# A change to a kernel

A Trainium2 kernel in raw Bass. Each change is traced through the code before it is run; then its result is given, and at the end why.

## The inputs

From the reference program:

~~~python
D_MODEL = 1024
BATCH = 1
SEQ = 256
DEPTH = 2
GRID_W = 64
CTX_LEN = 256
EPS = 1e-6
M_HEADS = 4
M_DH = D_MODEL // M_HEADS
M_WIDTH = M_HEADS * M_DH
M_CHUNK = 128
A_HEADS = 8
A_DH = D_MODEL // (2 * A_HEADS)
A_WIDTH = A_HEADS * 2 * A_DH
Q_BLOCK = 128
ROPE_BASE = 10000.0
H_WIDTH = D_MODEL
H_EMB = 33
H_FFN = 64
H_DECAY_MIN_PCT = 0.3
H_DECAY_MAX_PCT = 1.5
SHORT_CONV = 3
N_EXPERTS = 32
N_GROUPS = 4
TOPK_GROUPS = 1
TOP_K = 2
D_EXPERT = 512
MOE_BLOCK = 128
IN_SPLITS = (M_WIDTH, M_WIDTH, M_WIDTH, M_WIDTH, 4 * M_HEADS,
             A_WIDTH, A_WIDTH, A_WIDTH,
             H_WIDTH, H_WIDTH, H_WIDTH,
             3 * D_MODEL)
D_IN = sum(IN_SPLITS)
kernel_name = 'hybrid_mlstm_diffattn_hyena_moe_dit'
~~~

The reference program's inputs, by name, type and shape:

~~~text
x: float32 [1, 256, 1024]
c: float32 [1, 1024]
ctx: float32 [1, 256, 1024]
c_ctx: float32 [1024]
mod_w: float32 [2, 1024, 6144]
mod_b: float32 [2, 6144]
norm1_g: float32 [2, 1024]
norm2_g: float32 [2, 1024]
w_in: float32 [2, 1024, 13328]
merge_b: float32 [2, 3072]
m_conv_w: float32 [2, 3, 2048]
m_conv_b: float32 [2, 2048]
m_gate_b: float32 [2, 16]
m_norm_g: float32 [2, 256]
a_qnorm_g: float32 [2, 64]
a_knorm_g: float32 [2, 64]
a_lambda: float32 [2, 4, 64]
a_subln_g: float32 [2, 128]
h_conv_w: float32 [2, 3, 3072]
h_conv_b: float32 [2, 3072]
h_ffn_w1: float32 [2, 33, 64]
h_ffn_b1: float32 [2, 64]
h_ffn_w2: float32 [2, 64, 64]
h_ffn_b2: float32 [2, 64]
h_ffn_w3: float32 [2, 64, 2048]
h_freq: float32 [2, 64]
h_decay: float32 [2, 2048]
h_bias: float32 [2, 1024]
w_br_m: float32 [2, 1024, 1024]
w_br_a: float32 [2, 1024, 1024]
w_br_h: float32 [2, 1024, 1024]
w_out: float32 [2, 1024, 1024]
router_w: float32 [1024, 32]
router_b: float32 [32]
e_w1: float32 [2, 32, 1024, 512]
e_w3: float32 [2, 32, 1024, 512]
e_w2: float32 [2, 32, 512, 1024]
~~~

## The kernel

This version passes the check below. Parts that the changes do not touch are left out, as marked.

~~~python
import math
from contextlib import ExitStack, contextmanager
import numpy as np
import concourse.bass as bass
from concourse import mybir
P = 128
D = 1024
KC = D // P
SEQ = 256
NTOK = 2 * SEQ
DEPTH = 2
EPS = 1e-6
M_HEADS, M_DH = 4, 256
A_HEADS, A_DH = 8, 64
N_EXP, N_GRP, D_EXP, TOP_K = 32, 4, 512, 2
# ... lines 16 to 18 left out
SLOT = 128
# ... lines 20 to 57 left out
    def hand_over(self, sp, i, sem):
        sp.wait_ge(self.sems[i], self.counts[i])
        sp.sem_inc(sem, 16)
# ... lines 61 to 82 left out
        self.A = A
LEFT, PARITY = [], [0]
@contextmanager
def stage(nc, *names):
    PARITY[0] = 1 - PARITY[0]
    sems = [nc.alloc_semaphore(f"{name}_{PARITY[0]}") for name in names]
    yield sems
    for s in LEFT:
        nc.release_semaphore(s)
    LEFT[:] = sems
# ... lines 93 to 98 left out
def accumulate(pe, out, lhs, rhs, n):
    for k in range(n):
        last = pe.matmul(out, lhs(k), rhs(k), start=(k == 0), stop=(k == n - 1))
    return last
# ... lines 103 to 109 left out
def split_accumulate(pe, out, lhs, rhs, n, before=None):
# ... lines 111 to 116 left out
        last = pe.matmul(out, l_hi, r_lo, start=False, stop=(k == n - 1))
# ... lines 118 to 144 left out
    t0, ns = spans(l)
# ... lines 146 to 148 left out
    w_hi, w_lo = gate_weights(K, branch, s)
# ... lines 150 to 152 left out
        last = pe.matmul(out, w_hi[:, k, :], K.Hlo[:, k, t0:], start=False, stop=(k == KC - 1))
# ... lines 154 to 178 left out
    for dst, src in filter_consts(K, 0)[:4]:
        K.first.issue(sp, 9, dst, src)
    for dst, src in ((K.cols, K.A["d_cols"]), (K.modb, K.A["d_modb"])):
# ... lines 182 to 185 left out
    for dst, src in filter_consts(K, 0)[4:]:
# ... lines 187 to 193 left out
    for dst, src in constants:
        K.first.issue(sp, 6, dst, src)
def filter_consts(K, l):
    A = K.A
# ... lines 198 to 202 left out
    first = l == 0
# ... lines 204 to 210 left out
        zT, w1, w2, neg_t, w3, delta, _ = (dst for dst, _ in filter_consts(K, l))
# ... lines 212 to 225 left out
        cT, th = (K.f(kib, KC * 2).rearrange("p (k s) -> p k s", s=2) for kib in (163, 163.25))
# ... lines 227 to 229 left out
        K.mix_ahead = following = Ahead(nc, f"hyena{l}")
# ... lines 231 to 454 left out
    t0, ns = spans(l)
    nt = ns * SEQ
# ... lines 457 to 462 left out
        K.merge_ahead = ahead = Ahead(nc, f"merge{l}2")
# ... lines 464 to 480 left out
        back = K.ps[:, 6, 0:nt]
# ... lines 482 to 503 left out
            def turn(u, s):
                pe.wait_ge(z_ready, u + 1)
                pe.wait_ge(z_copied, u)
                for q in range(2 * ns):
                    last = pe.transpose(turned[:, q * P:q * P + P], z[s][:, q * P:q * P + P], K.ident)
                last.then_inc(z_turned, 1)
# ... lines 510 to 525 left out
            def step(u, s, first=False):
                project(u + 1, 1 - s, 0, None if first else u - 1)
                if not first:
                    synthesise(u - 1)
                project(u + 1, 1 - s, 1, u)
                turn(u, s)
                project(u + 1, 1 - s, 2, u)
                analyse(u)
# ... lines 534 to 581 left out
            def step(u, s, first=False, weights=True):
                if not first:
                    descale(u - 1)
                for j in range(3):
                    if j == 2:
                        copy_z(u)
                    centre(u + 1, 1 - s, j)
                    if weights:
                        weight(u + 2, s, j)
# ... lines 591 to 650 left out
            def step(u, s, first=False, weights=True):
                ch = Chain(v, chain, 3 if first else u * CHAIN + 2)
                if not first:
                    output(ch, u - 1, 1 - s)
                for j in range(3):
                    convolve(ch, u + 1, 1 - s, j)
                    if weights:
                        weight(u + 2, s, j)
                if not weights:
                    split_ahead(v, K, 2, ahead, 0)
                mix(ch, u, s)
                assert first or ch.n == CHAIN, ch.n
# ... lines 663 to 677 left out
def stage_merge(nc, K, l, branch, first):
    t0, ns = spans(l)
    nt = ns * SEQ
    order = {2: 0, 1: 1, 0: 2}[branch]
    with stage(nc, "tile_in0", "tile_in1", "cond_in", "cond_tanh", "cond_ready", "mod_in0", "mod_in1", "modulated", "mod_step", "first_rounded", "gate_split", "w_rounded", "w_split", "y_rounded", "y_split", "projected", "tanh_done", "gated",
# ... lines 683 to 688 left out
        K.mix_ahead = following = Ahead(nc, f"mix{l}{branch}")
# ... lines 690 to 694 left out
        GW = [gate_weights(K, branch, s) for s in range(2)]
# ... lines 696 to 698 left out
        th = [K.f((104 if branch else 194) + 2 * s, nt) for s in range(2)]
        bank = lambda s, j: gate_bank(branch, s) + j
# ... lines 701 to 899 left out
def stage_out(nc, K, l):
    t0, ns = spans(l)
    nt = ns * SEQ
    with stage(nc, "tile_in0", "tile_in1", "projected", "added", "squared", "summed", "w_rounded", "w_split", "y_rounded",
               "y_split") as (tile_in0, tile_in1, projected, added, squared, summed, w_rounded, w_split, y_rounded,
# ... lines 905 to 908 left out
        W = [halves(K, 168, 176, KC * 256, KC), halves(K, 88, 96, KC * 256, KC)]
# ... lines 910 to 988 left out
def stage_attention(nc, K, l):
    t0, ns = spans(l)
    nt = ns * SEQ
# ... lines 992 to 994 left out
    names = ("consts_in", "tile_in0", "tile_in1", "lam_step", "lam_sum", "q_projected", "k_projected", "v_projected",
             "squared", "v_copied", "summed", "rooted", "normed", "rotated", "roped", "scored", "maxed", "exped",
             "weighted", "turned", "copied", "mixed", "o_squared", "o_summed", "o_rooted", "unit_out", "chain", "acts",
             "q_split", "zeroed", "root_logs", "o_logs", "w_rounded", "w_split", "vt_copied", "v_turned")
    with stage(nc, *names) as (consts_in, tile_in0, tile_in1, lam_step, lam_sum, q_projected, k_projected, v_projected,
# ... lines 1000 to 1004 left out
        K.merge_ahead = ahead = Ahead(nc, f"merge{l}1")
        values_ahead = K.mix_ahead
        W = [halves(K, 160 + 8 * j, 164 + 8 * j, KC * P, KC) for j in range(3)]
# ... lines 1008 to 1089 left out
            def turn(u, n):
                pe.wait_ge(weighted, u * nq + n + 1)
                pe.wait_ge(copied, u * nq + n)
                for b in range(qtiles[n][1] // P):
                    last = pe.transpose(K.ps[:, 6, b * P:b * P + P], w[n % 2][:, b * P:b * P + P], K.ident)
                last.then_inc(turned, 1)
# ... lines 1096 to 1106 left out
            def step(u, s, first=False, more=True):
                v = (lambda *ks: project_v(u + 1, ks)) if more else (lambda *ks: None)
                q, k = (lambda *ks: project(u + 1, 0, ks, q_projected), lambda *ks: project(u + 1, 1, ks, k_projected)) if more else (
                    lambda *ks: None, lambda *ks: None)
                sums(u)
                if not first:
                    o_sums(u - 1)
                v(0, 1, 2, 3)
                rotate(u, s)
                v(4, 5, 6, 7)
                score(u, s, 0)
                pieces = [lambda: q(0, 1, 2, 3), lambda: q(4, 5, 6, 7), lambda: k(0, 1, 2, 3), lambda: k(4, 5, 6, 7)]
                for n in range(nq):
                    pieces[n]()
                    if not more and n < 2:
                        gate_products(pe, K, l, 1, ahead, 0, range(4 * n, 4 * n + 4))
                    if n == nq - 1:
                        for piece in pieces[nq:]:
                            piece()
                    else:
                        score(u, s, n + 1)
                    turn(u, n)
                    if n == 0 and more:
                        turn_v(u + 1)
                mix(u, s)
# ... lines 1132 to 1251 left out
        def _(v):
# ... lines 1253 to 1278 left out
            def unit(u, s, first=False, then=True, last=False):
# ... lines 1280 to 1286 left out
                for j in range(2):
# ... lines 1288 to 1293 left out
                    else:
                        for c in range(2):
                            part = slice(c * A_DH, c * A_DH + A_DH)
# ... lines 1297 to 1339 left out
def stage_mlstm(nc, K, l):
    t0, ns = spans(l)
    nt = ns * SEQ
# ... lines 1343 to 1348 left out
    with stage(nc, *names) as (raw_in0, raw_in1, w_rounded, w_split, qk_projected, centred, tapped, tanhed, qk_ready, v_projected,
# ... lines 1350 to 1353 left out
        raw_in = [raw_in0, raw_in1]
# ... lines 1355 to 1360 left out
        first = [t0, t0, 0, 0]
        th = K.f(194, NTOK)
        V = K.f(127, 4 * 257).rearrange("p (t d) -> p t d", t=4)
        U = [K.f(105 + 2 * i, NTOK) for i in range(2)]
        W = [K.f(109 + 8 * i, 4 * NTOK).rearrange("p (b t) -> p b t", b=4) for i in range(2)]
        den = K.f(125, 16)
        K.merge_ahead = ahead = Ahead(nc, f"merge{l}0")
        gates_ahead = K.mix_ahead
        sel = K.f(154, 8 * P).rearrange("p (r m) -> p r m", r=8)
        g, mag, low, E_all, A_all, M_all, B_all, zero_all = (K.f(109 + 2 * i, NTOK) for i in range(8))
        B, A, M, E, zero = (a[0:36, :] for a in (B_all, A_all, M_all, E_all, zero_all))
# ... lines 1372 to 1405 left out
        def _(pe):
# ... lines 1407 to 1424 left out
            def project_qk(h):
                for j in range(4):
# ... lines 1427 to 1432 left out
                    w_hi, w_lo = granule(h, j)
# ... lines 1434 to 1448 left out
            def project_o(h):
                for c in range(2):
                    w_hi, w_lo = granule(h, 6 + c)
# ... lines 1452 to 1465 left out
            def mix(h):
                for n, (t, d) in enumerate(outs):
# ... lines 1468 to 1471 left out
                    src = sources(t, d)
                    bank = K.ps[:, 4 + n % 4, 0:257]
                    accumulate(pe, bank, lambda i: W[d][:, src[i], t * P:t * P + P], lambda i: V[:, src[i], :],
                               len(src)).then_inc(summed, 1)
            def turn(h):
                pe.wait_ge(scaled, h * NT + NT)
                pe.wait_ge(tapped, min(h + 2, LAST) * 4 + 2)
                pe.wait_ge(unit_out, 2 * h)
                for c in range(2):
                    for i, t in enumerate(tiles):
                        last = pe.transpose(K.ps[:, turn_bank(h) + c, i * P:i * P + P], K.hs[:, t, h, c * P:c * P + P], K.ident)
                    last.then_inc(turned, 1)
# ... lines 1484 to 1506 left out
        def _(act):
# ... lines 1508 to 1521 left out
            def prepare(h):
                def centre(j):
# ... lines 1524 to 1527 left out
                    act.activation(qk[j][:, j % 2, first[j]:], K.ps[:, j, first[j]:], ACT.Identity,
                                   scale=K.cols[:, l, bass.ds(col, 1)],
# ... lines 1530 to 1553 left out
            def gate(h):
                for c in range(2):
                    act.wait_ge(o_projected, h * 2 + (c + 1))
                    act.activation(K.og[:, h * 2 + c, t0:], K.ps[:, o_bank(h) + c, t0:], ACT.Tanh, scale=0.5).then_inc(o_tanhed, 1)
                    weights_after(h, 5 + c)
                weights_after(h, 7)
# ... lines 1560 to 1615 left out
        def _(v):
# ... lines 1617 to 1654 left out
            def prepare(h, which):
                for j in which:
# ... lines 1657 to 1660 left out
                    src = K.ps[:, j, first[j]:].rearrange("p (s t) -> p s t", s=n)
# ... lines 1662 to 1674 left out
            def scale(h):
# ... lines 1676 to 1678 left out
            def gate(h):
                for c in range(2):
                    v.wait_ge(o_tanhed, h * 2 + (c + 1))
                    og = K.og[:, h * 2 + c, t0:]
                    v.tensor_scalar(og, og, 0.5, 0.5, ALU.mult, ALU.add).then_inc(o_ready, 1)
# ... lines 1684 to 1776 left out
def expert_tiles(K, l, e, s):
    up = lambda kib: K.f(kib, KC * D_EXP).rearrange("p (k f) -> p k f", k=KC)
    down = lambda kib: K.f(kib, 4 * D).rearrange("p (f d) -> p f d", f=4)
    places = (up(104 + 48 * s), up(120 + 48 * s), down(136 + 48 * s))
    return [(dst, K.A[w][l, bass.ds(e, 1)].rearrange("a p (k f) -> p (a k) f", k=k))
            for dst, w, k in zip(places, ("e_w1", "e_w3", "e_w2"), (KC, KC, 4))]
def stage_moe(nc, K, l):
    t0, ns = spans(l)
    nt = ns * SEQ
    T = nt // P
# ... lines 1787 to 1837 stand in the diff
            rstd = K.f(198, NTOK)[:, t0:NTOK]
            h_hi, h_lo = (K.r(kib, T * D).rearrange("p (t d) -> p t d", t=T) for kib in (152, 70))
            oh = K.r(168, T * A).rearrange("p (t n) -> p t n", t=T)
            early_turns, late_turns = [*range(T, 2 * T)][:3] + [*range(T)], [*range(T, 2 * T)][3:]
# ... lines 1842 to 1854 left out
            wsum = K.f(191.75, T)
            cnt, cum, start, nb, cumb, ovr, le = (K.f(192 + 0.125 * i, 32) for i in range(7))
            zero32 = K.f(193, 32)
            eb = K.f(193.25, 8)
# ... lines 1859 to 1867 stand in the diff
            def _(pe):
                keep_busy(pe, K, 3, 7 if ns == 2 else 4)
                pe.wait_ge(consts_in, 16)
                for k in range(KC):
                    pe.wait_ge(normed, (k + 1) * ns)
# ... lines 1873 to 1875 left out
                last.then_inc(logits, 1)
                def turn(n):
                    i, hf = n % T, n // T
                    for c in range(4):
                        k = 4 * hf + c
                        last = pe.transpose(turn_bank(n)[:, c * P:c * P + P], K.H[:, k, t0 + i * P:t0 + i * P + P], K.ident)
                    last.then_inc(h_turned, 1)
                for n in early_turns:
                    if n == 0:
                        pe.wait_ge(exped, 1)
                    turn(n)
                pe.wait_ge(routed, 1)
# ... lines 1888 to 1942 left out
            def _(v):
                ch = Chain(v, chain)
                def do(ins):
                    ch.then(ins)
                    ch.wait()
# ... lines 1948 to 1988 left out
                def rest(n):
                    v.wait_ge(h_copied, turns.index(n) + 1)
                    i, d = place(n)
                    remainder(v, h_lo[:, i, d], turn_bank(n), h_hi[:, i, d]).then_inc(h_split, 1)
                for n in range(T):
                    rest(n)
                v.wait_ge(counted, 1)
                do(v.tensor_copy(cnt, K.ps[:, 3, T * 32:T * 32 + 32]))
                do(v.tensor_tensor_scan(cum, cnt, zero32, 0.0, ALU.add, ALU.add))
                do(v.tensor_tensor(start, cum, cnt, ALU.subtract))
# ... lines 1999 to 2003 left out
                for c in range(A // 512):
                    at = slice(c * 512, c * 512 + 512)
                    for i in range(T):
                        do(v.tensor_scalar(oh[:, i, at], slot_iota[:, at], dest[:, i, 0:1], None, ALU.is_equal))
                        v.scalar_tensor_tensor(out=oh[:, i, at], in0=slot_iota[:, at], scalar=dest[:, i, 1:2], in1=oh[:, i, at].bitcast(F32),
                                               op0=ALU.is_equal, op1=ALU.add).then_inc(onehot, 1)
                    if c == 0:
# ... lines 2011 to 2028 stand in the diff
                v.tensor_scalar(eb[:, 1:2], eb[:, 1:2], float(A), None, ALU.add).then_inc(starts_ready, 1)
                do(v.tensor_copy(ints[:, START:START + 32], start[0:1, :]))
                do(v.tensor_copy(ints[:, OVER_N:OVER_N + 1], cumb[0:1, N_EXP - 1:N_EXP]))
                v.wait_ge(starts_turned, 1)
                do(v.tensor_copy(ints[:, OVER_E:OVER_E + 16], K.ps[0:1, 0, P:P + 16]))
                do(v.tensor_copy(ints[:, OVER_S:OVER_S + 16], K.ps[0:1, 0, 2 * P:2 * P + 16]))
                v.wait_ge(onehot, T * A // 512)
        with nc.Block() as block:
            number = lambda eng: eng.value_load(ints[0:1, OVER_N:OVER_N + 1], min_val=0, max_val=n_over)
            @block.sync
            def _(sp):
                n = number(sp)
                with sp.Fori(0, n_over) as b:
                    with sp.If(n > b):
                        e = sp.value_load(ints[0:1, bass.ds(b + OVER_E, 1)], min_val=0, max_val=N_EXP - 1)
                        for (dst, src), used, landed in zip(expert_tiles(K, l, e, 1), (o_half, o_up, o_down), (o_in1, o_in3, o_in2)):
                            sp.wait_ge(used, b)
                            sp.dma_start(dst, src).then_inc(landed, 16)
            @block.vector
            def _(v):
                n = number(v)
                with v.Fori(0, n_over) as b:
# ... lines 2051 to 2064 stand in the diff
                with pe.Fori(0, n_over) as b:
# ... lines 2066 to 2265 stand in the diff
            rows = K.f(48, 4 * nt).rearrange("p (r t) -> p r t", r=4)
            diag = K.f(56, 4 * nt).rearrange("p (r t n) -> p r t n", r=4, t=T)
            slot_of, w_first, w_second, w_slot = (K.f(64 + 0.25 * n, SC) for n in range(4))
            junk = [K.f(66 - 10 * n, nt) for n in range(2)]
            banks = 6
            @block.sync
            def _(sp):
                if l + 1 < DEPTH:
                    for dst, src in filter_consts(K, l + 1):
                        K.early.issue(sp, 3, dst, src)
            @block.vector
            def _(v):
                for c in range(SC):
                    v.tensor_scalar(slot_of[:, c:c + 1], K.pidx, float(c * P), None, ALU.add).then_inc(slots_ready, 1)
                for r, cols in enumerate((dest[:, :, 0:1], dest[:, :, 1:2], wsel[:, :, 0:1], wsel[:, :, 1:2])):
                    v.tensor_tensor(diag[:, r], K.ident.rearrange("p (a n) -> p a n", a=1).to_broadcast([P, T, P]), cols.to_broadcast([P, T, P]),
                                    ALU.mult).then_inc(diags, 1)
                v.wait_ge(slots_ready, SC)
                v.wait_ge(rows_copied, 4)
                def weigh(c):
                    v.wait_ge(w_ready, c)
                    for j, w in enumerate((w_first, w_second)):
                        v.scalar_tensor_tensor(out=junk[j], in0=rows[:, j, :], scalar=slot_of[:, c:c + 1], in1=rows[:, 2 + j, :], op0=ALU.is_equal,
                                               op1=ALU.mult, accum_out=w[:, c:c + 1]).then_inc(combine_step, 1)
                    v.wait_ge(combine_step, 3 * c + 2)
# ... lines 2291 to 2312 left out
            def _(pe):
# ... lines 2314 to 2316 left out
                def turn(c):
                    for hf in range(2):
                        n = 2 * c + hf
                        if n >= 2:
                            pe.wait_ge(y_split, n - 1)
                        for k in range(4):
                            last = pe.transpose(K.ps[:, n % 2, k * P:k * P + P], ys[:, 4 * hf + k, c * P:c * P + P], K.ident)
                        last.then_inc(y_turned, 1)
# ... lines 2325 to 2344 left out
            def _(act):
# ... lines 2346 to 2348 left out
                for n in range(2 * SC):
                    act.wait_ge(y_turned, n + 1)
                    act.wait_ge(w_ready, n // 2 + 1)
                    act.activation(y_hi[:, n // 2, n % 2 * 512:n % 2 * 512 + 512], K.ps[:, n % 2, :], ACT.Copy,
                                   scale=w_slot[:, n // 2:n // 2 + 1]).then_inc(y_rounded, 1)
# ... lines 2354 to 2360 left out
def build(nc, A):
    K = Core(A)
    LEFT.clear()
    with ExitStack() as ctx:
        sb = lambda n, s, d=F32: ctx.enter_context(nc.sbuf_tensor(n, s, d))
        arena_at = -(-nc.sbuf_base // 32) * 32
        low, high = sb("low_arena", [P, CUT * 256]), sb("high_arena", [P, (200 - CUT) * 256])
# ... lines 2368 to 2376 left out
        K.f, K.r = place, rounded_at
        K.i = lambda kib, n: place(kib, n).bitcast(I32)
        K.ring = lambda s, n=3072: place(64 + 12 * s, n)
        chunked = lambda kib: K.f(kib, KC * NTOK).rearrange("p (k t) -> p k t", k=KC)
        K.X, K.H, K.Y, K.YB = chunked(0), chunked(16), chunked(32), chunked(48)
        K.dft = K.f(172, 4 * 2 * SEQ).rearrange("p (c t n) -> p c t n", c=4, t=2)
        K.spec = K.f(180, 2 * 2 * D).rearrange("p (c f n) -> p c f n", c=2, f=2)
        K.neg_m = K.f(132, 8 * NTOK).rearrange("p (r t) -> p r t", r=8)
        K.gate_cols = K.f(148, 2 * 4 * 36).rearrange("p (j t r) -> p j t r", j=2, t=4)
        K.masks = K.f(150, 2 * 2 * SEQ).rearrange("p (d b t) -> p d b t", d=2, b=2)
        K.hs = K.f(154, 4 * D).rearrange("p (t h c) -> p t h c", t=4, h=M_HEADS)
        K.og = K.YB
        K.Hhi, K.Hlo = (K.r(kib, KC * NTOK).rearrange("p (k t) -> p k t", k=KC) for kib in (16, 88))
        ident = sb("ident", [P, P]); K.ident = ident[:, :]
# ... lines 2391 to 2393 left out
        before = sb("before", [P, P]); K.before = before[:, :]
# ... lines 2395 to 2402 left out
        pidx = sb("pidx", [P, 1]); K.pidx = pidx[:, :]
        route = sb("route", [P, 16]); K.route = route[:, :]
        ints = sb("ints", [1, 96], I32); K.ints = ints[:, :]
        lam4 = sb("lam4", [A_DH, DEPTH * 4]); K.lam4 = lam4[:, :].rearrange("p (l n) -> p l n", l=DEPTH)
        ps = ctx.enter_context(nc.psum_tensor("ps", [P, 8, 512], F32))
        K.ps = ps[:, :, :]
        K.early = Early(nc, 4)
        K.first = Transfers(nc, "first_in", 10)
# ... lines 2411 to 2463 left out
    A = {"d_" + k: v for k, v in tables().items()}
# ... lines 2465 to 2490 left out
        for row, src in ((0, 0), (32, 8), (64, 4), (96, 12)):
# ... lines 2492 to 2519 left out
        A[name] = g[name].reshape(DEPTH, N_EXP, chunks, P, -1).transpose(0, 1, 3, 2, 4).reshape(DEPTH, N_EXP, P, -1)
# ... lines 2521 to 2534 left out
~~~

## The check

Each version is built for the chip and then run in the instruction-level simulator with its race detector on. The run must end, and the outputs must be finite and agree with the reference within bounds. A version can fail by a data race, a semaphore race, a deadlock, NaN or inf, wrong values, a read of memory that it has not written, or a refusal by the build. The simulator fills memory that was never written with NaN and refuses most reads of bytes that still belong to an earlier tile. The race detector takes semaphore waits and drains, with what follows from them, as order. Queue order serves between TensorE's matmuls and transposes, except in the row-tile case below; on another engine it does not order a compute instruction's write after an earlier compute instruction's read, whatever the distance. It also counts as data races, when nothing orders them, two engines on one PSUM bank and 32-partition quadrant, reads included; two matmuls from different row tiles of one tiling mode into one bank and quadrant; and two Pool instructions in which different Q7 cores both read or both write the same 16 partitions, the cores being counted from each operand's start partition. A wait on an engine's compute instruction covers its earlier compute instructions. Most reads of SBUF or PSUM bytes last written under another tensor's name are refused, padding included.

## Change 1, to the kernel above

~~~diff
--- before.py
+++ after.py
@@ -1787,51 +1787,66 @@
     A = TOP_K * nt
     SC = A // P
     S = SLOT // 2
-    SO = SLOT
+    HF = D_EXP // 2
     n_over = (A - 1) // (S + 1)
-    names = ("rooted", "scaled", "normed", "h_split", "slots_ready", "rows_made", "rows_copied", "diags", "w_ready", "pt_ready", "y_rounded", "y_split", "consts_in", "w2_in0", "w2_in1", "logits", "exped", "routed", "counted", "h_turned",
+    names = ("rooted", "scaled", "normed", "h_split", "slots_ready", "rows_made", "rows_copied", "diags", "w_ready", "pt_ready", "y_rounded", "y_split", "consts_in", "logits", "exped", "routed", "counted", "h_turned",
              "h_copied", "onehot", "gathered", "sorted_", "starts_turned", "starts_ready",
-             "o_in1", "o_in3", "o_in2", "o_half", "o_taken", "o_up", "o_tanh", "o_gated", "o_down", "o_out", "o_chain",
-             "raw_in0", "raw_in1", "raw_in2", "raw_in3", "w_rounded", "w_split", "w_used", "x_rounded", "x_split",
-             "tanh_done", "gate_step", "gated", "g_turned", "g_copied", "down_done", "stored", "half_copied", "summed",
-             "padded",
+             "o_in1", "o_in3", "o_in2", "o_taken", "o_half", "o_up", "o_tanh", "o_step", "o_gated", "o_turned", "o_copied", "o_down", "o_out", "o_back", "o_stored",
+             "quarter_in0", "quarter_in1", "quarter_in2", "quarter_in3", "quarter_in4", "quarter_in5", "quarter_in6", "quarter_in7", "w2_in0", "w2_in1",
+             "taken", "half_up", "up", "tanh_done", "gate_step", "gated", "g_turned", "g_copied", "down_done", "y_out", "y_back", "stored",
              "y_turned", "combined", "added", "combine_step", "chain")
-    with stage(nc, *names) as (rooted, scaled, normed, h_split, slots_ready, rows_made, rows_copied, diags, w_ready, pt_ready, y_rounded, y_split, consts_in, w2_in0, w2_in1, logits, exped, routed, counted, h_turned,
+    with stage(nc, *names) as (rooted, scaled, normed, h_split, slots_ready, rows_made, rows_copied, diags, w_ready, pt_ready, y_rounded, y_split, consts_in, logits, exped, routed, counted, h_turned,
                                h_copied, onehot, gathered, sorted_, starts_turned, starts_ready,
-                               o_in1, o_in3, o_in2, o_half, o_taken, o_up, o_tanh, o_gated, o_down, o_out, o_chain,
-                               raw_in0, raw_in1, raw_in2, raw_in3, w_rounded, w_split, w_used, x_rounded, x_split,
-                               tanh_done, gate_step, gated, g_turned, g_copied, down_done, stored, half_copied, summed,
-                               padded, y_turned, combined, added, combine_step, chain):
-        raw_in, w2_in = [raw_in0, raw_in1, raw_in2, raw_in3], [w2_in0, w2_in1]
+                               o_in1, o_in3, o_in2, o_taken, o_half, o_up, o_tanh, o_step, o_gated, o_turned, o_copied, o_down, o_out, o_back, o_stored,
+                               quarter_in0, quarter_in1, quarter_in2, quarter_in3, quarter_in4, quarter_in5, quarter_in6, quarter_in7, w2_in0, w2_in1,
+                               taken, half_up, up, tanh_done, gate_step, gated, g_turned, g_copied, down_done, y_out, y_back, stored,
+                               y_turned, combined, added, combine_step, chain):
+        quarter_in = [[quarter_in0, quarter_in1, quarter_in2, quarter_in3], [quarter_in4, quarter_in5, quarter_in6, quarter_in7]]
+        w2_in = [w2_in0, w2_in1]
         w1, w3, w2 = ([expert_tiles(K, l, 0, s)[i][0] for s in range(2)] for i in range(3))
-        xg = [K.f(16 + 4 * s, KC * SO).rearrange("p (k t) -> p k t", k=KC) for s in range(2)]
-        gg = [K.f(24 + 2 * s, 4 * SO) for s in range(2)]
-        th = [K.f(28 + 2 * s, 4 * SO) for s in range(2)]
+        xg = [K.f(16 + 2 * s, KC * S).rearrange("p (k t) -> p k t", k=KC) for s in range(2)]
+        th = [K.f(20 + s, HF) for s in range(2)]
+        part, g = K.f(22, HF), K.f(23, HF)
+        gT = [K.f(24 + s, HF).rearrange("p (j h t) -> p j h t", j=2, h=2) for s in range(2)]
+        y = [K.f(26 + 2 * s, D // 2) for s in range(2)]
         xs = K.f(32, KC * (A + SLOT)).rearrange("p (k t) -> p k t", k=KC)
         ys = K.f(68, KC * (A + SLOT)).rearrange("p (k t) -> p k t", k=KC)
         dest = K.route[:, 0:2 * T].rearrange("p (t j) -> p t j", j=2)
         wsel = K.route[:, 8:8 + 2 * T].rearrange("p (t j) -> p t j", j=2)
         ints = K.ints
         START, OVER_E, OVER_S, OVER_N = 0, 32, 48, 64
-        def load_quarter(sp, e, p):
+        def load_quarter(sp, e, s, p):
             k = 4 * (p % 2)
             src = K.A[("e_w1", "e_w3")[p // 2]][l, bass.ds(e, 1)].rearrange("a p (k f) -> p (a k) f", k=KC)
-            sp.dma_start((w1, w3)[p // 2][0][:, k:k + 4, :], src[:, k:k + 4, :]).then_inc(raw_in[p], 16)
+            sp.dma_start((w1, w3)[p // 2][s][:, k:k + 4, :], src[:, k:k + 4, :]).then_inc(quarter_in[s][p], 16)
         def load_down(sp, e, s):
             sp.dma_start(*expert_tiles(K, l, e, s)[2]).then_inc(w2_in[s], 16)
-        def up_products(pe, s, bank, i):
+        def raise_half(pe, s, i, ks):
             w = (w1, w3)[i][s]
+            for k in ks:
+                for h in range(2):
+                    last = pe.matmul(K.ps[h * S:h * S + S, 4 * s + i, 0:HF], xg[s][:, k, :], w[:, k, h * HF:h * HF + HF],
+                                     start=(k == 0), stop=(k == KC - 1))
+            return last
+        def turn_gated(pe, s):
+            for j in range(2):
+                last = pe.transpose(K.ps[:, 4 * s, HF + j * P:HF + j * P + P], g[:, j * P:j * P + P], K.ident)
+            return last
+        def gated_turned(s):
+            return K.ps[:, 4 * s, HF:2 * HF].rearrange("p (j h t) -> p j h t", j=2, h=2)
+        def lower(pe, s):
             for f in range(4):
-                last = accumulate(pe, K.ps[:, bank + i, f * SO:f * SO + SO], lambda k: w[:, k, f * P:f * P + P], lambda k: xg[s][:, k, :], KC)
+                for h in range(2):
+                    last = pe.matmul(K.ps[h * S:h * S + S, 4 * s + 2, :], gT[s][:, f % 2, f // 2, :], w2[s][:, f, h * 512:h * 512 + 512],
+                                     start=(f == 0), stop=(f == 3))
             return last
-        def down_products(pe, s, bank):
-            g = gg[s].rearrange("p (f t) -> p f t", f=4)
-            for d in range(KC):
-                last = accumulate(pe, K.ps[:, bank + d // 4, d % 4 * SO:d % 4 * SO + SO], lambda f: w2[s][:, f, d * P:d * P + P],
-                                  lambda f: g[:, f, :], 4)
+        def turn_back(pe, s):
+            for m in range(4):
+                last = pe.transpose(K.ps[:, 4 * s + 3, m * P:m * P + P], y[s][:, m * P:m * P + P], K.ident)
             return last
-        def outputs_of(bank):
-            return K.ps[:, bank:bank + 2, 0:4 * SO].rearrange("p b (k t) -> p b k t", k=4)
+        def keep(v, s, r):
+            return v.tensor_copy(ys[:, :, bass.ds(r, S)].rearrange("p (h m) t -> p m h t", h=2),
+                                 K.ps[:, 4 * s + 3, :].rearrange("p (m h t) -> p m h t", m=4, h=2))
         with nc.Block() as block:
             sb3 = lambda kib, n=32: K.f(kib, T * n).rearrange("p (t e) -> p t e", e=n)
             total = K.ps[:, 4, t0:NTOK]
@@ -1859,9 +1874,9 @@
             @block.sync
             def _(sp):
                 K.early.hand_over(sp, 3, consts_in)
-                K.early.hand_over(sp, 0, raw_in0)
+                K.early.hand_over(sp, 0, quarter_in[0][0])
                 for p in range(1, 4):
-                    sp.sem_inc(raw_in[p], 16)
+                    sp.sem_inc(quarter_in[0][p], 16)
                 K.early.hand_over(sp, 1, w2_in0)
                 clear_left(sp)
             @block.tensor
@@ -2011,18 +2026,18 @@
                         for n in range(T, 2 * T):
                             rest(n)
                 do(v.tensor_scalar(nb, cnt, float(S), None, ALU.is_gt))
-                for j in range(1, -(-(nt - S) // SO)):
-                    do(v.scalar_tensor_tensor(out=nb, in0=cnt, scalar=float(S + SO * j), in1=nb, op0=ALU.is_gt, op1=ALU.add))
+                for j in range(1, -(-(nt - S) // S)):
+                    do(v.scalar_tensor_tensor(out=nb, in0=cnt, scalar=float(S + S * j), in1=nb, op0=ALU.is_gt, op1=ALU.add))
                 do(v.tensor_tensor_scan(cumb, nb, zero32, 0.0, ALU.add, ALU.add))
                 do(v.tensor_tensor(ovr, cumb, nb, ALU.subtract))
-                do(v.scalar_tensor_tensor(out=ovr, in0=ovr, scalar=-float(SO), in1=start, op0=ALU.mult, op1=ALU.add))
+                do(v.scalar_tensor_tensor(out=ovr, in0=ovr, scalar=-float(S), in1=start, op0=ALU.mult, op1=ALU.add))
                 do(v.tensor_scalar(le, cumb, K.pidx, None, ALU.is_le))
                 do(v.tensor_reduce(eb[:, 0:1], le, AX.X, ALU.add))
                 do(v.tensor_scalar(eb[:, 0:1], eb[:, 0:1], float(N_EXP - 1), None, ALU.min))
                 do(v.tensor_scalar(le, K.iota, eb[:, 0:1], None, ALU.is_equal))
                 do(v.tensor_tensor(le, le, ovr, ALU.mult))
                 do(v.tensor_reduce(eb[:, 1:2], le, AX.X, ALU.add))
-                do(v.tensor_scalar(eb[:, 2:3], K.pidx, float(SO), float(S - A), ALU.mult, ALU.add))
+                do(v.tensor_scalar(eb[:, 2:3], K.pidx, float(S), float(S - A), ALU.mult, ALU.add))
                 do(v.tensor_tensor(eb[:, 1:2], eb[:, 1:2], eb[:, 2:3], ALU.add))
                 do(v.tensor_tensor(eb[:, 3:4], cumb[:, N_EXP - 1:N_EXP], K.pidx, ALU.is_gt))
                 do(v.tensor_tensor(eb[:, 1:2], eb[:, 1:2], eb[:, 3:4], ALU.mult))
@@ -2051,14 +2066,18 @@
                     with v.If(n > b):
                         r = v.value_load(ints[0:1, bass.ds(b + OVER_S, 1)], min_val=0, max_val=A)
                         v.wait_ge(o_up, b)
-                        v.tensor_copy(xg[1], xs[:, :, bass.ds(r, SO)]).then_inc(o_taken, 1)
+                        v.tensor_copy(xg[1], xs[:, :, bass.ds(r, S)]).then_inc(o_taken, 1)
                         v.wait_ge(o_tanh, b + 1)
-                        v.scalar_tensor_tensor(out=th[1], in0=th[1], scalar=1.0, in1=K.ps[:, 2, 0:4 * SO], op0=ALU.add,
-                                               op1=ALU.mult).then_inc(o_chain, 1)
-                        v.wait_ge(o_chain, b + 1)
-                        v.wait_ge(o_down, b)
-                        v.scalar_tensor_tensor(out=gg[1], in0=th[1], scalar=0.5, in1=K.ps[:, 3, 0:4 * SO], op0=ALU.mult,
+                        v.wait_ge(o_gated, b)
+                        v.scalar_tensor_tensor(out=part, in0=th[1], scalar=1.0, in1=K.ps[:, 4, 0:HF], op0=ALU.add,
+                                               op1=ALU.mult).then_inc(o_step, 1)
+                        v.wait_ge(o_step, b + 1)
+                        v.wait_ge(o_up, b + 1)
+                        v.wait_ge(o_turned, b)
+                        v.scalar_tensor_tensor(out=g, in0=part, scalar=0.5, in1=K.ps[:, 5, 0:HF], op0=ALU.mult,
                                                op1=ALU.mult).then_inc(o_gated, 1)
+                        v.wait_ge(o_back, b + 1)
+                        keep(v, 1, r).then_inc(o_stored, 1)
             @block.tensor
             def _(pe):
                 n = number(pe)
@@ -2066,200 +2085,145 @@
                     with pe.If(n > b):
                         pe.wait_ge(o_in1, b * 16 + 16)
                         pe.wait_ge(o_taken, b + 1)
-                        up_products(pe, 1, 2, 0).then_inc(o_half, 1)
+                        raise_half(pe, 1, 0, range(KC)).then_inc(o_half, 1)
                         pe.wait_ge(o_in3, b * 16 + 16)
-                        up_products(pe, 1, 2, 1).then_inc(o_up, 1)
+                        raise_half(pe, 1, 1, range(KC)).then_inc(o_up, 1)
                         pe.wait_ge(o_gated, b + 1)
+                        turn_gated(pe, 1).then_inc(o_turned, 1)
+                        pe.wait_ge(o_copied, b + 1)
                         pe.wait_ge(o_in2, b * 16 + 16)
-                        pe.wait_ge(o_out, b)
-                        down_products(pe, 1, 6).then_inc(o_down, 1)
+                        lower(pe, 1).then_inc(o_down, 1)
+                        pe.wait_ge(o_out, b + 1)
+                        pe.wait_ge(o_stored, b)
+                        turn_back(pe, 1).then_inc(o_back, 1)
             @block.scalar
             def _(act):
+                act.preload_act_table(ACT.Exp)
                 n = number(act)
                 with act.Fori(0, n_over) as b:
                     with act.If(n > b):
-                        r = act.value_load(ints[0:1, bass.ds(b + OVER_S, 1)], min_val=0, max_val=A)
-                        act.wait_ge(o_up, b + 1)
-                        act.wait_ge(o_gated, b)
-                        act.activation(th[1], K.ps[:, 2, 0:4 * SO], ACT.Tanh, scale=0.5).then_inc(o_tanh, 1)
+                        act.wait_ge(o_half, b + 1)
+                        act.wait_ge(o_step, b)
+                        act.activation(th[1], K.ps[:, 4, 0:HF], ACT.Tanh, scale=0.5).then_inc(o_tanh, 1)
+                        act.wait_ge(o_turned, b + 1)
+                        act.wait_ge(o_down, b)
+                        act.activation(gT[1], gated_turned(1), ACT.Copy).then_inc(o_copied, 1)
                         act.wait_ge(o_down, b + 1)
-                        act.activation(ys[:, :, bass.ds(r, SO)].rearrange("p (b k) t -> p b k t", b=2), outputs_of(6), ACT.Copy).then_inc(o_out, 1)
+                        act.wait_ge(o_back, b)
+                        act.activation(y[1], K.ps[:, 6, :], ACT.Copy).then_inc(o_out, 1)
         with nc.Block() as block:
-            GR = KC
-            EARLY = 4
-            pair_of = lambda i: (w1, w3)[i // 4][0][:, 2 * (i % 4):2 * (i % 4) + 2, :]
-            part = lambda kib: K.r(kib, 2 * D_EXP).rearrange("p (k f) -> p k f", k=2)
-            homes = [152 + 8 * q for q in range(4)] + ([52, 60, 88, 96] if ns == 1 else [])
-            NB = len(homes)
-            PRE = range(EARLY // 2) if ns == 2 else range(EARLY)
-            MID, POST = (range(2, 4), range(0)) if ns == 2 else (range(EARLY, EARLY + 1), range(EARLY + 1, GR))
-            OWN = range(NB, GR)
-            w_hi, w_lo = [part(kib) for kib in homes], [part(kib + 4) for kib in homes]
-            x2 = K.r(16, KC * 2 * S).rearrange("p (k h t) -> p k h t", k=KC, h=2)
-            u_all = K.f(20, 2 * D_EXP).rearrange("p (i f) -> p i f", i=2)
-            u, g = u_all[0:S], u_all[:, 0, :]
-            low = K.f(24, 2 * D_EXP)[0:S, :].rearrange("p (i f) -> p i f", i=2)
-            tanh = K.f(28, D_EXP)[0:S, :]
-            gT = K.f(30, 4 * SLOT).rearrange("p (f t) -> p f t", f=4)
             @block.sync
             def _(sp):
-                def quarter(e, p):
-                    sp.wait_ge(w_split, e * GR + (2 * p + 2 - GR))
-                    load_quarter(sp, e, p)
-                def body(e, s, first=False, last=False):
-                    quarter(e + 1, 2)
-                    quarter(e + 1, 3)
-                    if not last:
-                        quarter(e + 2, 0)
-                        quarter(e + 2, 1)
-                    if not first:
-                        sp.wait_ge(down_done, e)
-                    load_down(sp, e + 1, 1 - s)
-                quarter(1, 0)
-                quarter(1, 1)
-                body(0, 0, first=True)
-                with sp.Fori(0, N_EXP // 2 - 2) as i:
-                    for s in range(1, 3):
-                        body(i * 2 + s, s % 2)
-                body(N_EXP - 3, 1)
-                body(N_EXP - 2, 0, last=True)
+                def body(e, s):
+                    sp.wait_ge(half_up, e + 1)
+                    for p in range(2):
+                        load_quarter(sp, e + 2, s, p)
+                    sp.wait_ge(up, e + 1)
+                    for p in range(2, 4):
+                        load_quarter(sp, e + 2, s, p)
+                    sp.wait_ge(down_done, e + 1)
+                    load_down(sp, e + 2, s)
+                for p in range(4):
+                    load_quarter(sp, 1, 1, p)
+                load_down(sp, 1, 1)
+                with sp.Fori(0, N_EXP // 2 - 1) as i:
+                    for s in range(2):
+                        body(i * 2 + s, s)
             @block.tensor
             def _(pe):
-                def raise_(e, first=False):
-                    pe.wait_ge(x_split, e + 1)
+                pe.sem_inc(stored, 2)
+                def raise_(e, s, i):
+                    if i == 0:
+                        pe.wait_ge(taken, e + 1)
+                    for p in range(2):
+                        pe.wait_ge(quarter_in[s][2 * i + p], (e - s) * 8 + 16)
+                        last = raise_half(pe, s, i, range(4 * p, 4 * p + 4))
+                    last.then_inc((half_up, up)[i], 1)
+                def back(e, s):
+                    pe.wait_ge(y_out, e + 1)
+                    pe.wait_ge(stored, e + 1)
+                    turn_back(pe, s).then_inc(y_back, 1)
+                def step(e, s, first=False, more=True):
+                    if more:
+                        raise_(e + 1, 1 - s, 0)
+                    pe.wait_ge(gated, e + 1)
+                    turn_gated(pe, s).then_inc(g_turned, 1)
                     if not first:
-                        pe.wait_ge(summed, e)
-                    for i in range(GR):
-                        pe.wait_ge(w_split, e * GR + (i + 1))
-                        for j in range(2):
-                            k = 2 * (i % 4) + j
-                            out = K.ps[:, i // 4, :]
-                            x = x2[:, k].rearrange("p h t -> p (h t)")
-                            pe.matmul(out, x, w_hi[i % NB][:, j, :], start=(k == 0), stop=False)
-                            last = pe.matmul(out, x, w_lo[i % NB][:, j, :], start=False, stop=(k == KC - 1))
-                        last.then_inc(w_used, 1)
-                def turn(e):
-                    pe.wait_ge(gated, e + 1)
-                    for f in range(4):
-                        last = pe.transpose(K.ps[:, 2, f * P:f * P + P], g[:, f * P:f * P + P], K.ident)
-                    last.then_inc(g_turned, 1)
-                def lower(e, s):
+                        back(e - 1, 1 - s)
+                    if more:
+                        raise_(e + 1, 1 - s, 1)
+                    pe.wait_ge(g_copied, e + 1)
                     pe.wait_ge(w2_in[s], (e - s) * 8 + 16)
-                    pe.wait_ge(g_copied, e + 1)
-                    pe.wait_ge(stored, e)
-                    for d in range(KC):
-                        last = accumulate(pe, K.ps[:, 4 + 2 * s + d // 4, d % 4 * SLOT:d % 4 * SLOT + SLOT],
-                                          lambda f: w2[s][:, f, d * P:d * P + P], lambda f: gT[:, f, :], 4)
-                    last.then_inc(down_done, 1)
-                pe.wait_ge(padded, 2)
-                raise_(0, first=True)
-                turn(0)
+                    lower(pe, s).then_inc(down_done, 1)
+                raise_(0, 0, 0)
+                raise_(0, 0, 1)
+                step(0, 0, first=True)
                 with pe.Fori(0, N_EXP // 2 - 1) as i:
-                    for s in range(2):
-                        raise_(i * 2 + (s + 1))
-                        lower(i * 2 + s, s)
-                        turn(i * 2 + (s + 1))
-                raise_(N_EXP - 1)
-                lower(N_EXP - 2, 0)
-                turn(N_EXP - 1)
-                lower(N_EXP - 1, 1)
+                    for s in range(1, 3):
+                        step(i * 2 + s, s % 2)
+                step(N_EXP - 1, 1, more=False)
+                back(N_EXP - 1, 1)
             @block.scalar
             def _(act):
-                act.preload_act_table(ACT.Exp)
-                def round_(e, i, free=True):
-                    if i % 2 == 0:
-                        act.wait_ge(raw_in[i // 2], e * 16 + 16)
-                    if free:
-                        act.wait_ge(w_used, e * GR + (i + 1 - NB))
-                    act.activation(w_hi[i % NB], pair_of(i), ACT.Copy).then_inc(w_rounded, 1)
-                def take(e):
-                    r = act.value_load(ints[0:1, bass.ds(e + START, 1)], min_val=0, max_val=A)
-                    act.activation(x2[:, :, 0, :], xs[:, :, bass.ds(r, S)], ACT.Copy).then_inc(x_rounded, 1)
-                def step(e, s, first=False, more=True):
-                    for i in OWN:
-                        round_(e, i)
+                if ns == 1:
+                    act.preload_act_table(ACT.Exp)
+                def gate(e, s):
+                    act.wait_ge(half_up, e + 1)
+                    act.activation(th[s], K.ps[:, 4 * s, 0:HF], ACT.Tanh, scale=0.5).then_inc(tanh_done, 1)
+                def step(e, s, more=True):
                     if more:
-                        for i in PRE:
-                            round_(e + 1, i)
-                    act.wait_ge(w_used, e * GR + GR)
-                    if not first:
-                        act.wait_ge(gated, e)
-                    act.activation(low, K.ps[S:2 * S, 0:2, :], ACT.Copy).then_inc(half_copied, 1)
-                    if more:
-                        take(e + 1)
-                    act.wait_ge(summed, e + 1)
-                    act.activation(tanh, u[:, 0, :], ACT.Tanh, scale=0.5).then_inc(tanh_done, 1)
-                    if ns == 2 and more:
-                        for i in MID:
-                            round_(e + 1, i)
-                    if not first:
-                        store(e - 1, 1 - s)
-                    if ns == 1 and more:
-                        for i in MID:
-                            round_(e + 1, i)
+                        gate(e + 1, 1 - s)
                     act.wait_ge(g_turned, e + 1)
-                    act.activation(gT[:, :, 0:S], K.ps[:, 2, :].rearrange("p (f t) -> p f t", f=4)[:, :, 0:S], ACT.Copy).then_inc(g_copied, 1)
-                    if more:
-                        for i in POST:
-                            round_(e + 1, i)
-                def store(e, s):
-                    r = act.value_load(ints[0:1, bass.ds(e + START, 1)], min_val=0, max_val=A)
+                    act.activation(gT[s], gated_turned(s), ACT.Copy).then_inc(g_copied, 1)
                     act.wait_ge(down_done, e + 1)
-                    act.activation(ys[:, :, bass.ds(r, S)].rearrange("p (b k) t -> p b k t", b=2),
-                                   K.ps[:, 4 + 2 * s:6 + 2 * s, :].rearrange("p b (k t) -> p b k t", k=4)[:, :, :, 0:S],
-                                   ACT.Copy).then_inc(stored, 1)
-                take(0)
-                for i in range(NB):
-                    round_(0, i, free=False)
-                step(0, 0, first=True)
+                    act.activation(y[s], K.ps[:, 4 * s + 2, :], ACT.Copy).then_inc(y_out, 1)
+                gate(0, 0)
+                step(0, 0)
                 with act.Fori(0, N_EXP // 2 - 1) as i:
                     for s in range(1, 3):
                         step(i * 2 + s, s % 2)
                 step(N_EXP - 1, 1, more=False)
-                store(N_EXP - 1, 1)
-                act.wait_ge(stored, N_EXP)
             @block.vector
             def _(v):
-                def rest(e, i):
-                    v.wait_ge(w_rounded, e * GR + (i + 1))
-                    v.tensor_tensor(w_lo[i % NB], pair_of(i), w_hi[i % NB].bitcast(F32), ALU.subtract).then_inc(w_split, 1)
-                def take(e):
+                def take(e, s):
                     r = v.value_load(ints[0:1, bass.ds(e + START, 1)], min_val=0, max_val=A)
-                    v.wait_ge(x_rounded, e + 1)
-                    v.tensor_tensor(x2[:, :, 1, :], xs[:, :, bass.ds(r, S)], x2[:, :, 0, :].bitcast(F32), ALU.subtract).then_inc(x_split, 1)
-                def step(e, s, first=False, more=True):
-                    for i in OWN:
-                        rest(e, i)
-                    if more:
-                        for i in PRE:
-                            rest(e + 1, i)
+                    v.tensor_copy(xg[s], xs[:, :, bass.ds(r, S)]).then_inc(taken, 1)
+                def half(e, s, first=False):
+                    v.wait_ge(tanh_done, e + 1)
                     if not first:
-                        v.wait_ge(g_turned, e)
-                    v.wait_ge(half_copied, e + 1)
-                    v.tensor_tensor(u, K.ps[0:S, 0:2, :], low, ALU.add).then_inc(summed, 1)
-                    if more:
-                        take(e + 1)
-                    v.wait_ge(tanh_done, e + 1)
-                    v.wait_ge(summed, e + 1)
-                    v.scalar_tensor_tensor(out=tanh, in0=tanh, scalar=1.0, in1=u[:, 0, :], op0=ALU.add,
+                        v.wait_ge(gated, e)
+                    v.scalar_tensor_tensor(out=part, in0=th[s], scalar=1.0, in1=K.ps[:, 4 * s, 0:HF], op0=ALU.add,
                                            op1=ALU.mult).then_inc(gate_step, 1)
+                def gate(e, s):
+                    v.wait_ge(up, e + 1)
                     v.wait_ge(gate_step, e + 1)
-                    v.scalar_tensor_tensor(out=u[:, 0, :], in0=tanh, scalar=0.5, in1=u[:, 1, :], op0=ALU.mult,
+                    v.scalar_tensor_tensor(out=g, in0=part, scalar=0.5, in1=K.ps[:, 4 * s + 1, 0:HF], op0=ALU.mult,
                                            op1=ALU.mult).then_inc(gated, 1)
-                    if more:
-                        for i in (*MID, *POST):
-                            rest(e + 1, i)
-                v.memset(gT, 0.0).then_inc(padded, 1)
-                v.memset(u_all, 0.0).then_inc(padded, 1)
-                v.wait_ge(padded, 2)
-                take(0)
-                for i in range(NB):
-                    rest(0, i)
+                def store(e, s):
+                    r = v.value_load(ints[0:1, bass.ds(e + START, 1)], min_val=0, max_val=A)
+                    v.wait_ge(y_back, e + 1)
+                    keep(v, s, r).then_inc(stored, 1)
+                def step(e, s, first=False, then=True):
+                    half(e + 1, 1 - s)
+                    if not first:
+                        store(e - 1, 1 - s)
+                    if then:
+                        take(e + 2, s)
+                    v.wait_ge(g_turned, e + 1)
+                    gate(e + 1, 1 - s)
+                take(0, 0)
+                take(1, 1)
+                half(0, 0, first=True)
+                gate(0, 0)
                 step(0, 0, first=True)
-                with v.Fori(0, N_EXP // 2 - 1) as i:
+                with v.Fori(0, N_EXP // 2 - 2) as i:
                     for s in range(1, 3):
                         step(i * 2 + s, s % 2)
-                step(N_EXP - 1, 1, more=False)
+                step(N_EXP - 3, 1)
+                step(N_EXP - 2, 0, then=False)
+                store(N_EXP - 2, 0)
+                store(N_EXP - 1, 1)
+                v.wait_ge(stored, N_EXP + 2)
         with nc.Block() as block:
             y_hi, y_lo = (K.r(kib, SC * D).rearrange("p (c d) -> p c d", c=SC) for kib in (104, 136))
             pt = K.r(32, SC * nt).rearrange("p (c t) -> p c t", c=SC)
~~~

### Trace

1. Hunks in order.
- Hunk 1: the overflow width goes from 128 to S = 64. Semaphore names change. Tiles: `xg` at 16 and 18 KiB, `th` 20 and 21, `part` 22, `g` 23, `gT` 24 and 25, `y` 26 and 28. New helpers use banks 4s to 4s+3.
- Hunk 2: the hand-over goes to `quarter_in[0][p]`.
- Hunk 3: the overflow counts and starts step by S.
- Hunks 4 and 5: overflow block (s = 1, banks 4 to 7) and main block rewritten. The high and low splitting of weights is gone, and `ys` is now written by VectorE.

2. Space. `xg[s]` is 8·64·4 = 2048 bytes, `th`, `part`, `g` and `gT` are 1024 each, `y` is 2048. The last ends at 30 KiB. `xs` starts at 32 and spans 8·1152·4 = 36 KiB for nt = 512, so it ends where `ys` begins at 68, and `ys` ends at 104 where `w1[0]` begins. Nothing overlaps. Semaphores rise from 61 to 66; the total with the previous stage cannot be formed.

3. Layout. `raise_half` puts token t, feature h·256+c at partition h·64+t, column c. `turn_gated` gives `gT[c',j,h,t]` = feature h·256+j·128+c'. `lower` takes `gT[s][:, f % 2, f // 2, :]`, which is features f·128 onward and agrees with `w2[s][:, f, ...]`. `turn_back` and `keep` map dimension h·512+m·128+n' to chunk h·4+m, as `(h m)` says. The indices are consistent.

4. Are the interleaved h groups safe with `start`? Output partitions are 0–63 and 64–127, so different quadrants. The Trainium skill's PSUM page says `first_mm` clears one bank over the written quadrants only, so the groups do not disturb each other. Both use all 128 rows, hence one row tile. `turn_gated` clears bits in bank 4s after its accumulation is complete. Operands are all fp32, the moving width is at most 512, and output starts at partition 64 are legal column tiles. Closed.

5. Overflow counts. A block count B over k experts needs 64B + k ≤ 1024, so B ≤ 15 = 1023 // 65. For A = 512, B ≤ 7 = 511 // 65. An expert of 512 needs 7 blocks: the first comparison plus j = 1..6. The start is `start + S + S*(b - previous)`, which the `eb` lines form. Garbage in an expert's last window, past its own tokens, ends before start of the next expert plus 64 and, where there is a next expert, is all rewritten by main stores. Closed.

6. Overflow block, trip b. `o_half` b+1 lets ScalarE read bank 4; `o_tanh` then lets VectorE read it; `o_gated` lets TensorE write bank 4's upper half; `o_turned` lets ScalarE copy; TensorE waits `o_copied`. So bank 4 never has two users. Bank 6 returns through `o_out`, bank 7 through `o_stored`. Reuse is covered: `part` by `o_gated` b, `g` by `o_turned` b, `th` by `o_step` b, `gT` by `o_down` b, `y` by `o_back` b, `xg` by `o_up` b. Weight DMAs wait `o_half`, `o_up`, `o_down`. No gap.

7. Main block, first trips. VectorE takes experts 0 and 1. TensorE does `raise_(0,0,0)`, `raise_(0,0,1)`, then `step(0)`: `raise_(1,1,0)` needs `taken` 2 and `quarter_in[1]` 16, both supplied. VectorE's `gate(0)` gives `gated` 1; TensorE turns, raises (1, second half); ScalarE has run `gate(1)` and then copies on `g_turned` 1. `lower(0)` follows `g_copied` 1. VectorE meanwhile runs `half(1)`, `take(2)`, waits `g_turned` 1, `gate(1)`. No cycle.

8. Middle trip e = 10. TensorE `raise_(11,1,0)` needs `taken` 12, given in VectorE `step(9)` after `store(8)`, which needs `y_back` 9 from TensorE `step(9)`. That `back(8)` needs only `y_out` 9 from ScalarE `step(8)`. The SP body for e = 9 loads expert 11 after `half_up` 10 and `up` 10; `down_done` 10 precedes `step(10)`. Quarter value for e = 11, s = 1 is 96, the sixth load. It runs.

9. Last trips. TensorE loops e = 1..30 then 31; ScalarE likewise; VectorE loops 1..28, then 29, 30, `store(30)`, `store(31)`. `take(31)` is in `step(29)`. SP bodies 0..29 load up to 31. `stored` ends at 2 + 32 = 34 = `N_EXP + 2`. Counts agree.

10. Is `pe.sem_inc(stored, 2)` a race with VectorE's increments? VectorE's first follows `y_back` 1, which follows the TensorE increment in its stream. `back(e)` waits e+1, meaning stores through e−2, exactly the previous reader of bank 4s+3. Closed.

11. Bank and tile reuse in the main block.
- Bank 4s: `raise_(e+2)` follows the `g_copied` e+1 wait.
- Bank 4s+1: its VectorE read precedes `gated` e+1.
- Bank 4s+2: `lower(e+2)` follows `back(e)`, which waited `y_out` e+1.
- `th[s]`: `gate(e+2)` follows `half_up` e+3, after TensorE waited `gated` e+1.
- `y[s]`: ScalarE's `down_done` wait covers the earlier `back(e-2)`.
- `gT[s]`: ScalarE already waited `down_done` for e−2.
- `xg[s]`: `take(e+2)` follows `gate(e)`'s wait on `up`.
- `part` and `g` wait `gated` and `g_turned`.
All ordered.

12. Do successive `ys` stores overlap unordered? They overlap when a count is below 64. For e ≤ 29, `store(e-1)` precedes `take(e+2)`, whose increment feeds `raise_`, the tanh and `half(e+2)` before `store(e)`. `store(30)` follows `gated` 32, issued after `store(29)`. For `store(31)`, `back(31)` demands `stored` ≥ 32, only stores through 29, so `store(30)` to `store(31)` is ordered by VectorE's queue alone. These are two writes with no read between. The check names a write after an earlier read as what such a queue does not order; it does not name write after write. The Trainium skill calls the VectorE queue strict FIFO and says the next operation waits for the pipe to empty, with a warning only on reading just-written data. In values the later write lands last, so the result is right; a strict detector could still object.

13. Engine legality. `keep` reads PSUM and writes SBUF with three free dimensions; each `scalar_tensor_tensor` has one PSUM tensor input; GpSimd is not used. Removing `padded` drops the memsets, but every column of `part`, `g`, `gT` and `y` is written before its read, since all 128 partitions are filled by the two halves. Padding of `xs` is written in left-out lines; reads there shrink.

14. Weighing. No missing wait was found for cross-engine use, and counts close at both ends. The riskiest new access is bank 4s shared by products and the turned gate, closed by `pe.wait_ge(g_copied, e + 1)`. The remaining doubt is the last pair of stores in step 12. The forecast is a pass, with a data race the likeliest alternative.

Verdict before the run: it passes the check (chance of passing: 66 in 100).

### Result

The version failed with a data race.

~~~text
RaceCondition: Single-core race (core 0)
WRITE(low_arena) without proper synchronization with prior op WRITE(low_arena) which is DVE instruction #1268, but this WRITE is only synchronized with DVE instructions through #1267.
Prior Instruction I-9464 : DVE TensorCopy out=[dt.float32@low_arena_set:R[DVE_tmp_9469][[26624, 128], [1152, 4], [4608, 2], [1, 64]]] in=[dt.float32@ps_set+1536:[[4096, 128], [1, 512]]]  update:S[stored_1]++1
Current Instruction I-9481 : DVE TensorCopy out=[dt.float32@low_arena_set:R[DVE_tmp_9486][[26624, 128], [1152, 4], [4608, 2], [1, 64]]] in=[dt.float32@ps_set+3584:[[4096, 128], [1, 512]]]  update:S[stored_1]++1
~~~

## Trying a fix

Step 12 found this: I-9464 reads `ps_set+1536` (bank 3, `store(30)`), I-9481 `ps_set+3584` (bank 7, `store(31)`), and order reaches only DVE #1267, not #1268. A wait for `stored` at 2 + 31 = `N_EXP + 1` before `store(31)` must supply it.

~~~diff
--- before.py
+++ after.py
@@ -2223,4 +2223,5 @@
                 step(N_EXP - 2, 0, then=False)
                 store(N_EXP - 2, 0)
+                v.wait_ge(stored, N_EXP + 1)
                 store(N_EXP - 1, 1)
                 v.wait_ge(stored, N_EXP + 2)
~~~

The value 33 needs TensorE's 2 and all 31 increments of stores 0 to 30, so the write of `store(31)` follows that of `store(30)`. `back(31)` needs only 32, so no cycle arises. Earlier pairs are ordered through `taken` or `gated`, and overflow trips through `o_stored` and `o_back`. No tile or semaphore is added. The remaining risk is a fault hidden in the following block or in layer 1. Chance of passing: 86 in 100.

The patched version passed the check.

The pass confirms that the missing order was between these two stores and that the added line cures it. It says nothing of a chip, where the patched version was not run. The change stays whole, and the patch adds one wait. The code shows no other place to mend: in the overflow block `turn_back` already waits `o_stored` b before `o_back` b+1.

## Why change 1 failed

The deciding rule comes from the check: queue order serves between TensorE's matmuls and transposes, the row-tile case apart, and on VectorE it does not order two writes to the same bytes, as the message applies it. The old kernel's `pe.wait_ge(stored, e)` in `lower` held each store behind all earlier ones.

Chip harm is unclear: the Trainium skill's VectorE page says the drain is no data-visibility fence and reports stale reads, and no run here tested how two writes land on a chip.

The trace in hindsight. Step 12 reached the exact pair but took the check's silence on write after write as leaving it open, and granted only that a strict detector could object. The check counts semaphore waits and drains, with what follows from them, as order, and among compute instructions lets queue order serve only between TensorE's matmuls and transposes, the row-tile case apart. That already decided the case against the pair.

The step also used the VectorE page too freely: the page calls the drain a start-to-start gap, not a data-visibility fence, and says that a next op which is not held starts earlier. So the step's "In values the later write lands last" was asserted and not shown.

Step 10 computed that `back(e)` covers stores only through e−2, but closed on bank reuse without asking about `ys`. Step 14's "No missing wait was found for cross-engine use" is true, and the step kept the last pair of stores as its remaining doubt; the fault lies on one engine, not between two. Step 8's "needs only `y_out` 9" leaves out that `back(8)` also waits for `stored` 9, that is stores 0 to 6; this makes no cycle. These counts hold on recount: 61 and 66 semaphores, `quarter_in[1]` at 96 for expert 11, and `stored` ending at 34, in the patched version too, since its added line only waits.

To carry over. When stores with overlapping windows run on an engine other than TensorE and their semaphore wait is loosened to cover only the store before last, check that waits or drains, directly or through other engines, still order each store after the one just before it, at the tail of the loop as well; under this check that engine's queue order alone does not order the two writes.
